# A change to a kernel

A Trainium2 kernel in Tile. Each change is traced through the code before it is run; then its result is given, and at the end why.

## The inputs

From the reference program:

~~~python
D_MODEL = 1024
BATCH = 1
SEQ = 512
DEPTH = 2
CHUNK = 64
Q_BLOCK = 128
A_WIDTH = D_MODEL // 2
CONV_WIDTH = 31
B_WIDTH = D_MODEL // 2
LRU_BLOCKS = 8
LRU_BLOCK_DIM = B_WIDTH // LRU_BLOCKS
LRU_CONV_WIDTH = 4
LRU_C = 8.0
IN_WIDTH = 2 * A_WIDTH + 2 * B_WIDTH
DIFF_HEADS = D_MODEL // 128
DIFF_HEAD_DIM = 64
DIFF_V_DIM = 2 * DIFF_HEAD_DIM
QK_WIDTH = DIFF_HEADS * 2 * DIFF_HEAD_DIM
V_WIDTH = DIFF_HEADS * DIFF_V_DIM
ROPE_THETA = 10000.0
D_FF = ((8 * D_MODEL // 3 + 255) // 256) * 256
LN_EPS = 1e-5
DN_ALPHA = (2 * DEPTH) ** 0.25
DN_BETA = (8 * DEPTH) ** -0.25
N_EVEN = (DEPTH + 1) // 2
N_ODD = DEPTH // 2
NEG_INF = -1e30
HEAD_DIM = 64
H_SB = 4
H_FOX = 4
H_MLA = 4
H_DIL = 4
N_HEADS_OUT = H_SB + H_FOX + H_MLA + H_DIL
D_MIX = N_HEADS_OUT * HEAD_DIM
MLA_Q_LORA = 256
MLA_KV_LORA = 128
MLA_NOPE = 64
MLA_ROPE = 32
MLA_V = HEAD_DIM
DIL_BRANCHES = ((128, 1), (512, 4), (2048, 16))
N_BR = len(DIL_BRANCHES)
N_SB = 3 * H_SB * HEAD_DIM
N_GROUPS = 4
TOP_K = 2
def setup_inputs(seed=0):
    out = dict(first_inputs(seed))
    for name, value in second_inputs(seed + 1).items():
        if name != "x":
            out[name + "_2"] = value
    return out
def setup_inputs(seed=0):
    import zlib
    import numpy as np
    out = dict(_drawn_inputs(seed))
    spreads = {}
    factors = {'even_b_in': 3.58,
     'even_conv_b': 4.077,
     'even_cnorm_g': 5.371,
     'even_cnorm_b': 6.999,
     'even_lru_conv_b': 3.647,
     'even_b_a': 42.303,
     'even_b_x': 33.098,
     'odd_subln_g': 5.683,
     'b_forget_2': 8.0,
     'g_cq_2': 8.0,
     'g_ckv_2': 5.064,
     'g_head_2': 3.994,
     'b_group_2': 23.966,
     'b_expert_2': 8.0}
    for name, (base, spread) in spreads.items():
        noise = np.random.default_rng([zlib.crc32(name.encode()), seed]).standard_normal(out[name].shape)
        drawn = base * np.exp(spread * noise) if base else spread * noise
        out[name] = __import__('jax').numpy.asarray(drawn.astype(out[name].dtype))
    for name, factor in factors.items():
        out[name] = (out[name] * factor).astype(out[name].dtype)
    return out
~~~

## The kernel

This version passes the check below. Parts that the changes do not touch are left out, as marked.

~~~python
import math
from types import SimpleNamespace
from functools import partial
from itertools import cycle
from contextlib import ExitStack, contextmanager, nullcontext
import numpy as np
import concourse.bass as bass
import concourse.tile as tile
from concourse import mybir
from concourse._compat import with_exitstack
F32 = mybir.dt.float32
F32R = mybir.dt.float32r
BF16 = mybir.dt.bfloat16
I32 = mybir.dt.int32
AF = mybir.ActivationFunctionType
ALU = mybir.AluOpType
AX = mybir.AxisListType.X
PSUM = bass.MemoryType.PSUM
DRAM = bass.MemoryType.DRAM
P = 128
T = 512
NT = T // P
D = 1024
KD = D // P
DFF = 2816
ALPHA = math.sqrt(2.0)
LN_EPS = 1e-5
LAMBDA_INIT = 0.8 - 0.6 * math.exp(-0.3)
NEG = -1e30
NE = 16
# ... lines 31 to 36 stand in the diff
DBUF = 24
HELD = 4
PTAPS = 10
L0ORDER = (0, 4, 5, 1, 6, 7, 2, 3)
MIX = dict(mm=2, s=2, t=2, o=2)
DIFF = dict(mm=2, s=2, t=2, o=2)
_COLS = {}
def _cols_layout():
# ... lines 45 to 53 left out
NCOLS = _cols_layout()
_CF = {}
def _consts():
    parts = []
    at = 0
# ... lines 59 to 66 left out
    add("ident", np.eye(P))
# ... lines 68 to 79 left out
    add("iota", np.tile(f[None, :], (P, 1)))
    add("iota_p", p[:, None])
    add("hval", np.tile(np.arange(8)[None, :], (P, 1)))
# ... lines 83 to 86 left out
    c0 = _CF["iota"]
# ... lines 88 to 101 left out
    return np.concatenate(parts, axis=1)
CONSTS = _consts()
class _Net:
    def __init__(self, ctx, tc, a, out):
# ... lines 106 to 116 left out
        self.xs = [self.keep.tile([P, D], F32, name=f"x{i}") for i in range(NT)]
# ... lines 118 to 122 left out
    def load_constants(self):
        nc = self.nc
        self.cols = self.const.tile([P, NCOLS], F32, name="cols")
        nc.scalar.dma_start(self.cols, self.a["cols"])
# ... lines 127 to 130 left out
        nc.vector.tensor_copy(self.identb, self.c("ident"))
        self.ident = self.c("ident")
# ... lines 133 to 150 left out
    def c(self, name):
        o, n = _CF[name]
        return self.cf[:, o:o + n]
# ... lines 154 to 157 left out
    def col(self, name, i=0):
        o = _COLS[name] + i
        return self.cols[:, o:o + 1]
    def uid(self, s):
        self.n += 1
        return f"{s}_{self.n}"
    def banks(self, **bufs):
        free = iter(range(8))
        self.bank = {tag: cycle([next(free) for _ in range(n)]) for tag, n in bufs.items()}
    def ps(self, tag):
        return self.psum.tile([P, T], F32, tag=f"bank{next(self.bank[tag])}", name=self.uid(tag))
    def sm(self, shape, dtype=F32, tag=None, bufs=None):
        tag = tag or "sm" + "x".join(map(str, shape)) + str(dtype)[-4:]
        return self.small.tile(shape, dtype, tag=tag, name=self.uid("sm"), bufs=bufs)
    def split(self, hi, lo, x, eng=None):
        ins = self.nc.scalar.activation(hi, x, AF.Copy)
        self.last_lo = (eng or self.nc.vector).tensor_sub(lo, x, hi)
        return ins
# ... lines 176 to 179 left out
    def ring_tiles(self, pool, raws, parts):
        self.raws = self.raws + [pool.tile([P, 2048], F32, name=self.uid("raw")) for _ in range(raws)]
        self.parts = self.parts + [tuple(pool.tile([P, 2048], F32R, name=self.uid("wpart")) for _ in range(2))
                                   for _ in range(parts)]
        self.at = [0, 0]
    @contextmanager
    def ring_order(self, order, pool=None):
        parts = self.parts
        more = [tuple(pool.tile([P, 2048], F32R, name=self.uid("wmore")) for _ in range(2))] if pool else []
        self.parts, self.at[1] = [(parts + more)[n] for n in order], 0
        yield
        self.parts, self.at[1] = parts, 0
    def after_norm(self, wait=True):
        return self.tc.issue_after(self.ln_end.ins) if wait and self.ln_end else nullcontext()
    def weights(self, ap, kk, meanwhile=None, wait=False, pieces=1):
# ... lines 195 to 198 left out
        pieces = 4 if meanwhile else pieces
        for i in range(pieces):
            cs = slice(i * n // pieces, (i + 1) * n // pieces)
            if meanwhile:
                meanwhile(i)
            self.nc.sync.dma_start(raw[:, cs], ap[:, cs])
            with self.after_norm(wait):
                self.split(hi[:, cs], lo[:, cs], raw[:, cs])
# ... lines 207 to 213 left out
    def stationary(self, w, xT, cols, ps=None, toks=slice(0, T)):
        ps = self.ps("mm") if ps is None else ps
        for k in range(KD):
            self.mm3(ps[:, toks], [t[:, k, cols] for t in w], [t[:, k, toks] for t in xT],
                     k == 0, k == KD - 1)
        return ps
    def stationary_group(self, items, xT, between=(), tags=("mm",) * 4):
        out = [self.ps(t) for _, t in zip(items, tags)]
        for toks in [slice(0, 256), slice(256, T)] if between else [slice(0, T)]:
            for n, (o, (w, cols)) in enumerate(zip(out, items)):
                if between and toks.start == 0 and 1 <= n <= 2:
                    between[n - 1]()
                self.stationary(w, xT, cols, o, toks)
        return out
    def first_group(self, items, xT, rows):
        turn0, turn1, gain = self.late_ln(rows, on_pool=True)
        with self.tc.manual_schedule(engines={self.nc.tensor.engine}):
# ... lines 231 to 233 left out
    def project(self, hT, chunks, kts, scale, tile_major):
        nc = self.nc
        for half in range(2):
# ... lines 237 to 242 left out
            last = half == 1 and tile_major
            order = [(w, i) for i in range(NT) for w in ws] if last else [(w, i) for w in ws for i in range(NT)]
            for (w, k0, kk), i in order:
                if ps[i] is None:
# ... lines 247 to 250 left out
                if k0 + kk == kts:
                    nc.vector.scalar_tensor_tensor(self.xs[i][:, cs], self.xs[i][:, cs], scale, ps[i],
                                                   op0=ALU.mult, op1=ALU.add)
                    if last:
# ... lines 255 to 271 left out
    def ln_rows(self, li, t):
        self.nc.sync.dma_start(t, self.a["rows"][li:li + 1].to_broadcast([P, 2, D]))
        return t[:, 0], t[:, 1]
    def rsqrt(self, v, n):
        self.last_rsqrt = self.nc.gpsimd.tensor_tensor(v, v, self.half[:, :n], op=ALU.pow)
    def ln_scale(self, src, eps):
        nc = self.nc
        st = self.sm([P, 2, 6])
        for h in range(2):
            nc.vector.bn_stats(st[:, h], src[h])
        mv = self.sm([P, 2])
        nc.vector.bn_aggr(mv, st)
# ... lines 284 to 295 left out
    def ln_turned(self, i, li, bufs, bank="s"):
        nc = self.nc
        xT = self.xT
        for h in range(2):
            ps = self.ps(bank)
            for f in range(4):
                nc.tensor.transpose(ps[:, f * P:(f + 1) * P], self.xs[i][:, (4 * h + f) * P:(4 * h + f + 1) * P],
                                    self.ident)
            for f in range(4):
                n, fs = 4 * h + f, slice(f * P, (f + 1) * P)
                g, b = self.col("ln_g", 8 * li + n), self.col("ln_b", 8 * li + n)
# ... lines 307 to 311 left out
            self.last_act = self.split(o[0], o[1], bufs[h].rearrange("p (f t) -> p f t", f=4))
    def finish_ln(self, gen, li, bufs, eps=LN_EPS):
        self.late_li = li
        with self.tc.manual_schedule(engines={self.nc.tensor.engine}):
            for i, *src in gen:
                self.ln_norm(i, eps, *src)
                if 1 <= i < NT - 1:
                    self.ln_turned(i - 1, li, bufs[2 * i - 2:2 * i])
    def route_norm(self, l, li, steps):
        nc = self.nc
        mm = nc.tensor.matmul
        gb = self.ln_rows(li, self.raws[1].rearrange("p (a d) -> p a d", a=2))
        turned, stats = {}, {}
        def turn(i, h):
            ps, buf = self.ps("s"), self.grab()
            for f in range(4):
                fs = slice((4 * h + f) * P, (4 * h + f + 1) * P)
                nc.tensor.transpose(ps[:, f * P:(f + 1) * P], self.xs[i][:, fs], self.ident)
# ... lines 330 to 333 left out
            turned[i, h] = buf
        def logits(i):
            z = self.ps("o")[:, :20]
            for k in range(KD):
                mm(z, lhsT=turned[i, k // 4][:, k % 4 * P:(k % 4 + 1) * P], rhs=self.route_w[:, k, :20],
                   start=k == 0, stop=k == KD - 1)
            self.drop(turned[i, 0], turned[i, 1])
# ... lines 341 to 344 left out
        def norm(i):
# ... lines 346 to 349 left out
            with self.tc.issue_after(self.last_rsqrt.ins):
                nc.gpsimd.tensor_add(x, x, gb[1])
        for i in range(NT):
# ... lines 353 to 356 left out
            if i:
                turn(i - 1, 1)
# ... lines 359 to 362 left out
            turn(i, 0)
# ... lines 364 to 366 left out
        turn(NT - 1, 1)
        logits(NT - 1)
        norm(NT - 1)
    def late_ln(self, buf, bank="s", on_pool=False):
        def turn(i):
# ... lines 372 to 374 left out
        def gain():
            g, b = self.ln_rows(self.late_li, buf)
            eng = self.nc.gpsimd if on_pool else self.nc.vector
            with self.tc.issue_after((self.last_rsqrt if on_pool else self.ln_end).ins):
# ... lines 379 to 381 left out
        return [partial(turn, i) for i in range(2)] + [gain]
    def last_ln(self, gen, g, b, eps):
        nc = self.nc
        def finish(i):
            for cs in [slice(0, D)] if i < 2 else [slice(0, T), slice(T, D)]:
# ... lines 387 to 390 left out
        with self.tc.manual_schedule(engines={nc.tensor.engine, nc.gpsimd.engine, nc.vector.engine}):
# ... lines 392 to 397 left out
    def load_xT(self, g):
        x = self.xs[g]
        self.nc.sync.dma_start(x, self.a["xT"][:, 2 * g * T:(2 * g + 2) * T])
        for h in range(2):
            self.split(self.xT[0][:, 2 * g + h], self.xT[1][:, 2 * g + h], x[:, h * T:(h + 1) * T])
    def load_x(self):
        for i in range(NT):
            self.nc.scalar.dma_start(self.xs[i], self.a["xtok"][:, i * D:(i + 1) * D])
    def ffn(self, l, li):
        nc, tc, a, xT = self.nc, self.tc, self.a, self.xT
        with tc.tile_pool(name=f"ffn{l}", bufs=1) as pool, self.ring_order(((0, 1, 2, 3), (2, 3, 0, 1))[l], pool):
            rows = pool.tile([P, 2, D], F32, name=self.uid("rows"))
            m0 = 0
            for g, n in enumerate(FG):
                hT = [pool.tile([P, n, T], F32R, tag=f"h{i}", name=self.uid("h")) for i in range(2)]
                m = 0
                while m < n:
                    first = g == 0 and m == 0
                    step = 2 if first else 1
                    items = []
                    for j in range(step):
                        w = self.weights(a["gu"][l, m0 + m + j], KD, wait=not first, pieces=1 + first)
                        items += [(w, slice(0, P)), (w, slice(P, 2 * P))]
                    ps = self.first_group(items, xT, rows) if first else self.stationary_group(items, xT)
                    for j in range(step):
                        s = pool.tile([P, T], F32, tag="silu", name=self.uid("silu"), bufs=2)
                        nc.scalar.activation(s, ps[2 * j], AF.Silu)
                        nc.vector.tensor_mul(s, s, ps[2 * j + 1])
                        self.split(hT[0][:, m + j], hT[1][:, m + j], s)
# ... lines 427 to 436 left out
                last = g == len(FG) - 1
                gen = self.project(hT, chunks, n, ALPHA if g == 0 else 1.0, last)
                if last:
                    self.finish_ln(gen, li, [rows[:, n // 2, n % 2 * T:n % 2 * T + T] for n in range(4)])
                else:
                    for _ in gen:
                        pass
                m0 += n
    def conv_lru(self, li):
        nc, tc, a, xT = self.nc, self.tc, self.a, self.xT
        with tc.tile_pool(name="l0", bufs=1) as pool:
# ... lines 448 to 450 left out
            for n, c in enumerate(L0ORDER):
# ... lines 452 to 464 left out
                if c == 7:
                    with tc.manual_schedule(engines={nc.scalar.engine}):
# ... lines 467 to 594 left out
    def diff_attention(self, li):
        nc, tc, a, xT = self.nc, self.tc, self.a, self.xT
        with tc.tile_pool(name="l1", bufs=1) as pool, self.ring_order((2, 3, 0, 1), pool):
# ... lines 598 to 603 left out
            with tc.manual_schedule(engines={nc.tensor.engine}):
# ... lines 605 to 620 left out
                turned = lambda hs: sum((self.diff_turned(heads[h], h, gcol) for h in hs), [])
# ... lines 622 to 624 left out
                last = lambda i: self.out_add(xT, range(4, 8), (14, 15), 0, 1.0, False, [i])
# ... lines 626 to 633 left out
        nc.vector.tensor_reduce(s, pr, axis=AX, op=ALU.add)
# ... lines 635 to 742 left out
        at = []
# ... lines 744 to 748 left out
        for _, _, _, f in sorted(at, key=lambda x: x[:3]):
# ... lines 750 to 761 left out
        for _ in range(4):
# ... lines 763 to 791 left out
    def mixing(self, l, li):
        nc, tc, a, xT = self.nc, self.tc, self.a, self.xT
        small = self.small
        with tc.tile_pool(name=f"mix{l}", bufs=1) as pool, tc.tile_pool(name=f"mixs{l}", bufs=4) as self.small:
# ... lines 796 to 810 left out
            with tc.manual_schedule(engines={tc.nc.tensor.engine}):
# ... lines 812 to 818 left out
                n1 = self.natural(d1)
# ... lines 820 to 851 left out
    def section(self, xT, ids, rope=False, classes=False, first=None):
# ... lines 853 to 888 left out
        for toks in [slice(0, 256), slice(256, T)] if first else [slice(0, T)]:
            for j in range(4):
                if first and toks.start == 0 and 1 <= j <= 2:
                    r.steps.append((0.8, first[j - 1]))
# ... lines 893 to 910 left out
    def exp_rows(self, s, nm, scale, n):
# ... lines 912 to 914 left out
        nc.vector.tensor_reduce(mx, r, axis=AX, op=ALU.max)
# ... lines 916 to 922 left out
    def transposed(self, p, n):
        nc = self.nc
        pt = self.ps("t")
        for c in range(n):
            nc.tensor.transpose(pt[:, c * P:(c + 1) * P], p[:, c * P:(c + 1) * P], self.ident)
        at = self.grab()
# ... lines 929 to 932 left out
        p, at, steps = {}, {}, []
        def s(n):
            p[n] = scores(*units[n])
        def t(n):
            at[n] = self.transposed(*p.pop(n))
# ... lines 938 to 946 left out
    def dilated(self, br, sec):
# ... lines 948 to 958 left out
        def end(h):
# ... lines 960 to 973 left out
        def values(h, at):
# ... lines 975 to 977 left out
            end(h)
# ... lines 979 to 994 left out
        def values2(h, i2, at):
# ... lines 996 to 1002 left out
            if i2:
                end(h)
# ... lines 1005 to 1010 left out
    def natural(self, d):
        nc = self.nc
        buf = self.dram.tile([T, 264], F32, name=self.uid("perm"))
# ... lines 1014 to 1055 left out
    def heads_tile(self, r, out=None):
        r.out = self.outs.pop(0) if out is None else out
        r.o4 = r.out[:, :1024].rearrange("p (i h c) -> p i h c", i=NT, h=4)
    def head_norm(self, o, den, out):
# ... lines 1060 to 1063 left out
        nc.vector.tensor_reduce(ss, sq, axis=AX, op=ALU.add)
        self.drop(buf)
        r = self.sm([P, NT])
        if den is not None:
            nc.vector.reciprocal(r, den)
            for _ in range(2):
# ... lines 1070 to 1072 left out
        if den is not None:
            nc.vector.tensor_mul(ss, ss, r)
        nc.vector.tensor_mul(out, o, ss.unsqueeze(2).to_broadcast([P, NT, 64]))
    def heads_transposed(self, l, g, att, oT):
        nc = self.nc
        def f(kt):
            pt = self.ps("t")
            for i in range(NT):
                c = i * 256 + kt * P
                nc.tensor.transpose(pt[:, i * P:(i + 1) * P], att.out[:, c:c + P], self.ident)
# ... lines 1083 to 1087 left out
    def out_add(self, oT, kts, ids, k0, scale, last, tiles=range(NT)):
        ps = {}
        def f(half, i, n):
# ... lines 1091 to 1095 left out
            if n == len(kts) - 1:
                x = self.xs[i][:, half * T:(half + 1) * T]
                self.nc.vector.scalar_tensor_tensor(x, x, scale, ps[0], op0=ALU.mult, op1=ALU.add)
                if last and i == NT - 1:
# ... lines 1100 to 1139 left out
    def mla_heads(self, l, mla):
# ... lines 1141 to 1143 left out
        def normed(f):
            if f == 0:
                r.cT, r.u = ([self.grab() for _ in range(3)] for _ in range(2))
# ... lines 1147 to 1150 left out
            for i in range(NT):
                nc.tensor.transpose(pt[:, i * P:(i + 1) * P], mla.mt[i][:, f * P:(f + 1) * P], self.ident)
# ... lines 1153 to 1172 left out
        def turned(i):
            for b, dst in zip(qkt[i], (r.qT, r.kT)):
                pt = self.ps("t")
                for h in range(4):
                    nc.tensor.transpose(pt[:96, h * P:(h + 1) * P], b[:, h * 96:(h + 1) * 96], self.ident)
# ... lines 1178 to 1182 left out
        for i in range(NT + 1):
            if i < NT:
                r.steps.append((1.6, partial(project, i)))
            if i:
                r.steps.append((0.9, partial(turned, i - 1)))
        return r
    def rope_rows(self, eng, i, out, x):
        n = x.shape[1]
        cm, sn = (self.c(k)[:, 16 * i:16 * i + 16].unsqueeze(1).to_broadcast([P, n, 16]) for k in ("cosm", "sinm"))
        t = [self.sm([P, n, 16]) for _ in range(4)]
# ... lines 1193 to 1199 left out
    def forget_row(self, l, mla):
        nc = self.nc
        pt = self.ps("t")
        for i in range(NT):
            nc.tensor.transpose(pt[:4, i * P:(i + 1) * P], mla.mt[i][:, 416:420], self.ident)
        bufs = [self.grab() for _ in range(3)]
        y, e, c = (b[:4] for b in bufs)
        nc.vector.tensor_scalar(y, pt[:4], self.cols[:4, _COLS["b_forget"] + l:_COLS["b_forget"] + l + 1], None,
# ... lines 1208 to 1215 left out
        mla.crow = cp = self.pool.tile([96, T], BF16, tag="cp", name=self.uid("cp"))
# ... lines 1217 to 1223 left out
    def softmax_heads(self, sec, q, k, scale, row, end):
# ... lines 1225 to 1228 left out
        def scores(h, i):
# ... lines 1230 to 1232 left out
            if row is not None:
                mm(s[:, :n], lhsT=self.mask("sel")[:96, h * P:(h + 1) * P], rhs=row.crow[:, :n], start=False, stop=False)
            mm(s[:, i * P:n], lhsT=self.identb, rhs=self.mask("m_causal"), start=False, stop=True)
            if (h, i) == (3, NT - 1):
                end()
# ... lines 1238 to 1254 left out
    def stick_breaking(self, sec):
# ... lines 1256 to 1260 left out
        def scores(u):
# ... lines 1262 to 1265 left out
            s = ss[u] = self.ps("st"[u % 2])
# ... lines 1267 to 1305 left out
            if 0 <= u - skew < len(units):
                n = NT - units[u - skew][1]
                r.steps.append((0.21 * n * (n + 1) / 2, partial(sums, u - skew)))
            if 0 <= u - skew - 1 and units[u - skew - 1][1] == 0:
                r.steps.append((0.7, partial(values, units[u - skew - 1][0])))
        return r
    def moe(self, l, li, last):
        nc, tc = self.nc, self.tc
# ... lines 1314 to 1320 stand in the diff
            more = [self.pool.tile([P, D], F32, name=self.uid("raw")) for _ in range(6)]
            self.halves += halves[2:] + more + halves[:2]
            tile_ = lambda shape, dt, name: self.pool.tile(shape, dt, name=self.uid(name))
            self.gT, self.hT = ([tile_([P, k, P], F32R, name) for _ in range(2)] for k, name in ((KD, "gT"), (4, "hT")))
            self.h, self.y = tile_([P, T], F32, "hm"), tile_([P, D], F32, "ym")
            with tc.tile_pool(name=f"route{l}", bufs=1) as rp:
                self.route(rp)
            free = self.xT
            for c in range(2):
                self.parts.append([t[:, 4 * c:4 * c + 4].rearrange("p k n -> p (k n)") for t in free])
            with tc.tile_pool(name=f"last{l}", bufs=1) as rp:
                self.last_rows = rp.tile([P, 2, D], F32, name="rows") if last else None
                self.moe_blocks(li)
        self.raws, self.parts = ring
        with tc.tile_pool(name=f"combine{l}", bufs=1) as pool:
            eps = LN_EPS / ALPHA ** 2
            if last:
                self.last_ln(self.combine(), self.last_rows[:, 0], self.last_rows[:, 1], eps)
            else:
                self.finish_ln(self.combine(), li, [pool.tile([P, T], F32, name=self.uid("turn")) for _ in range(4)], eps)
# ... lines 1341 to 1347 left out
    def moe_fetch(self, q, e=None):
        m, c = self.CHUNKS[q // 2]
        w = self.a[m][self.l, 0:1, c] if e is None else self.a[m][self.l, bass.ds(e, 1), c]
        n = q % 2 * D
        self.nc.sync.dma_start(self.halves[q], w[:, :, n:n + D].rearrange("e p n -> (e p) n"))
    def moe_split(self, q, eng=None):
        n = q % 2 * D
        self.split(*[t[:, n:n + D] for t in self.parts[q // 2]], self.halves[q], eng)
# ... lines 1356 to 1409 stand in the diff
        def replace_first(qs):
            replace(qs, b + 1, *will)
        p1, p3, py = self.ps("mm"), [self.ps("mm"), self.ps("o")], [self.ps("mm") for _ in range(2)]
        h, hT, y, gT = self.h, self.hT, self.y, self.gT
        cs = [slice(0, 256), slice(256, T)]
        pt = self.ps("t")
        def up(p, i, k, cols=slice(0, T)):
            self.mm3(p[:, cols], [t[:, k] for t in gT], [w[:, cols] for w in self.moe_part(i + k // 4, k % 4)],
                     k == 0, k == KD - 1)
        def turn(n):
            for f in (2 * n, 2 * n + 1):
                nc.tensor.transpose(pt[:, f * P:(f + 1) * P], h[:, f * P:(f + 1) * P], self.ident)
        def parts(n):
            self.split(hT[0][:, 2 * n:2 * n + 2], hT[1][:, 2 * n:2 * n + 2],
# ... lines 1424 to 1435 left out
        if last:
# ... lines 1437 to 1446 left out
        if last:
            S = self.moe_part(0, 0)[0].rearrange("p (i t) -> p i t", i=NT)
            for i in range(NT):
                nc.vector.tensor_scalar(S[:, i], self.c("iota"), self.last_tok[:, i:i + 1], None, op0=ALU.is_equal)
            add(0, 1)
        else:
            will = self.moe_turns(b)
            replace_first([0, 1])
        for k in range(KD):
            up(p3[1], 2, k, cs[1])
            if k == 5:
                turn(0)
                parts(0)
        gate(1)
# ... lines 1461 to 1467 stand in the diff
        replace([11])
        for n, ps in enumerate(turned):
            self.split(*[t[:, 4 * n:4 * n + 4] for t in gT], ps)
        down(1, 0)
        if last:
            add(4, 5)
            self.bank["mm"] = cycle((4, 5, 6, 7, 0, 1, 2, 3))
            self.ym = [[self.ps("mm") for _ in range(2)] for _ in range(NT)]
            y = [t.rearrange("p (c k) t -> p c (k t)", c=2) for t in gT]
            for c in range(2):
                down(c, 1)
                self.split(y[0][:, c], y[1][:, c], py[c])
            for c in range(2):
                for i in range(NT):
                    for n in range(2):
                        nc.tensor.matmul(self.ym[i][c], lhsT=S[:, i], rhs=y[n][:, c], start=n == 0, stop=n == 1)
            add(6, 7)
            return
        for c in range(2):
            down(c, 1)
            nc.scalar.activation(y[:, c * T:(c + 1) * T], py[c], AF.Copy)
            if c == 0:
                replace_first([2, 3])
        nc.gpsimd.indirect_dma_start(out=self.yd, in_=y, in_offset=None, bounds_check=2 * T - 1, oob_is_err=False,
                                     out_offset=bass.IndirectOffsetOnAxis(ap=self.sidx[:, b:b + 1], axis=0))
    def route(self, pool):
        nc = self.nc
        v = nc.vector
        t = lambda shape, dt=F32, pool=pool: pool.tile([P] + list(shape), dt, name=self.uid("rt"))
        bc = lambda x, n, shape: x.unsqueeze(n).to_broadcast([P] + list(shape))
        mm = nc.tensor.matmul
        counts = t([9, NE], BF16)
        v.memset(counts, 0.0)
        with self.tc.manual_schedule(engines={nc.sync.engine}):
            for i, qs in enumerate(((), (2, 3), (4, 5), range(6, 12))):
                nc.sync.dma_start(self.xd[i * P:(i + 1) * P, :], self.xs[i])
# ... lines 1504 to 1506 left out
        fw = bc(self.c("firstw"), 1, [20, 4])
        def first_max(x):
            m, q, mark = t([20]), t([20]), t([20, 4])
            v.tensor_reduce(m, x, axis=AX, op=ALU.max)
            v.tensor_tensor(mark, x, bc(m, 2, [20, 4]), op=ALU.is_equal)
            v.tensor_mul(mark, mark, fw)
            v.tensor_reduce(q, mark, axis=AX, op=ALU.max)
            v.tensor_tensor(mark, mark, bc(q, 2, [20, 4]), op=ALU.is_equal)
# ... lines 1515 to 1517 left out
        m1, mark, place = first_max(lg)
        og = place[:, :, 0]
        rest = t([20, 4])
        v.scalar_tensor_tensor(rest, mark, -3e38, lg, op0=ALU.mult, op1=ALU.add)
        v.tensor_mul(A[:, 0], bc(og, 3, [NT, 4, 4]), place[:, :, 1:])
        m2, _, place = first_max(rest)
        v.tensor_mul(A[:, 1], bc(og, 3, [NT, 4, 4]), place[:, :, 1:])
        A = A.rearrange("p c i g e -> p c (i g e)")
        v.tensor_add(counts[:, 4:8].rearrange("p i e -> p (i e)"), A[:, 0], A[:, 1])
        before = self.ps("mm")[:, :80]
# ... lines 1528 to 1530 left out
        before = before.rearrange("p (i e) -> p i e", e=NE)
        ge, ds, d = t([NT, 4]), t([NT, 4]), t([NT])
        v.tensor_sub(ge, lg.rearrange("p (i r) c -> p i r c", i=NT)[:, :, 0], bc(m1[:, :, 0], 2, [NT, 4]))
        v.tensor_sub(ds, m2[:, :, 1:], m1[:, :, 1:])
        v.tensor_mul(ds, ds, og)
        v.tensor_reduce(d, ds, axis=AX, op=ALU.add)
        nc.scalar.activation(ge, ge, AF.Exp)
        last = nc.scalar.activation(d, d, AF.Exp)
        with self.tc.issue_after(last.ins):
            nc.scalar.preload_act_table_set("silu_and_others")
        r0, first = t([NT]), self.y[:, :T].rearrange("p (i s) -> p i s", i=NT)
        with self.tc.manual_schedule(engines={v.engine, nc.tensor.engine}):
            v.tensor_scalar(r0, counts[:, 4:8, 0], -float(T), float(T), op0=ALU.mult, op1=ALU.add)
            v.tensor_add(r0, r0, before[:, :NT, 0])
            v.tensor_tensor(first, bc(self.c("iota"), 1, [NT, P]), bc(r0, 2, [NT, P]), op=ALU.is_equal)
            def tokens(h):
                ps = self.ps("s")
                for f in range(4):
                    fs = slice((4 * h + f) * P, (4 * h + f + 1) * P)
                    for i in range(NT):
                        mm(ps[:, f * P:(f + 1) * P], lhsT=self.xs[i][:, fs], rhs=first[:, i], start=i == 0, stop=i == NT - 1)
                return partial(self.split, *[g[:, 4 * h:4 * h + 4] for g in self.gT], ps.rearrange("p (f t) -> p f t", f=4))
            split = [tokens(0)]
            nb, end, one, st = (t([NE]) for _ in range(4))
            v.memset(one, 1.0)
            cmp = t([NE, 4])
            v.tensor_tensor(cmp, bc(before[:, NT], 2, [NE, 4]), bc(self.c("some"), 1, [NE, 4]), op=ALU.is_ge)
            v.tensor_reduce(nb, cmp, axis=AX, op=ALU.add)
# ... lines 1559 to 1564 stand in the diff
            v.tensor_mul(tmp[0], A4, bc(before[:, :NT], 1, [2, NT, NE]))
            v.tensor_mul(tmp[1].rearrange("p c i e -> p (c i) e"), A4.rearrange("p c i e -> p (c i) e"), bc(st, 1, [8, NE]))
            v.tensor_reduce(rk, tmp[0].rearrange("p c i e -> p (c i) e"), axis=AX, op=ALU.add)
            v.tensor_reduce(bs, tmp[1].rearrange("p c i e -> p (c i) e"), axis=AX, op=ALU.add)
            cmp = t([8, 3])
            v.tensor_tensor(cmp, bc(rk, 2, [8, 3]), bc(self.c("full"), 1, [8, 3]), op=ALU.is_ge)
# ... lines 1571 to 1626 stand in the diff
        buf = self.grab()
        self.route_w = buf[:, :320].rearrange("p (k e) -> p k e", k=KD)
        self.route_sum, b_route = buf[:, 320:360], buf[:, 360:380]
        nc.sync.dma_start(b_route, self.a["b_route"][l:l + 1, :].to_broadcast([P, 20]))
        for n, name in enumerate(("ln_g", "ln_b")):
            o, w = _COLS[name] + 8 * li, self.route_w[:, :, 20 * n:20 * n + 20]
            nc.sync.dma_start(w, self.a["w_route"][l].rearrange("p (k e) -> p k e", k=KD))
            nc.vector.tensor_mul(w, w, self.cols[:, o:o + KD].unsqueeze(2).to_broadcast([P, KD, 20]))
        ps = self.ps("o")[:, :40]
        for k in range(KD):
            nc.tensor.matmul(ps, lhsT=self.negones, rhs=self.route_w[:, k], start=k == 0, stop=k == KD - 1)
        nc.vector.tensor_scalar(self.route_sum[:, :20], ps[:, :20], -1.0, None, op0=ALU.mult)
        nc.vector.tensor_sub(self.route_sum[:, 20:], b_route, ps[:, 20:])
        self.halves = [self.raws[0][:, n * D:(n + 1) * D] for n in range(2)]
# ... lines 1641 to 1677 stand in the diff
    usual = dict(mm=4, s=2, t=1, o=1)
    def part(k, f, banks=usual):
        if True:
            n.banks(**banks)
            f()
            if stop == k:
                [f() for f in n.late_ln(n.ring.tile([P, 2, D], F32, name="rows"))]
    n.late_ln, late = lambda *x, **k: 3 * [lambda *x: setattr(n, 'hold', False)], n.late_ln
    if stop is not None and stop > 100:
        l = 0
        if stop > 101:
# ... lines 1689 to 1693 left out
            n.last_act = n.split(n.parts[0][0][:, :1], n.parts[0][1][:, :1], n.xs[0][:, 1:2])
# ... lines 1695 to 1719 left out
def _layout(i):
# ... lines 1721 to 1724 left out
    o["xtok"] = x.reshape(NT, P, D).transpose(1, 0, 2).reshape(P, NT * D)
# ... lines 1726 to 1743 left out
    for l in range(2):
        both = np.concatenate([i["ffn_w_gate"][l], i["ffn_w_up"][l]], axis=1)
# ... lines 1746 to 1762 left out
    both = np.concatenate([i["w_group_2"], i["w_expert_2"]], axis=2)
    o["w_route"] = np.stack([_b_chunk(w, 0, 8, 0, 20) for w in both])
    o["b_route"] = np.concatenate([i["b_group_2"], i["b_expert_2"]], axis=1)
    o["w_uqkv"] = np.stack([np.concatenate([_b_chunk(w, 0, 2, 0, 384), wk], axis=1)
                            for w, wk in zip(i["w_uq_2"], i["w_ukv_2"])])
    cols = np.zeros((P, NCOLS), np.float32)
    def put(name, v, at=0):
        v = v.reshape(-1, P).T
        cols[:, _COLS[name] + at:_COLS[name] + at + v.shape[1]] = v
# ... lines 1772 to 1785 left out
    for l in range(2):
        cols[:4, _COLS["b_forget"] + l] = i["b_forget_2"][l]
# ... lines 1788 to 1794 left out
    o["cols"] = cols
    o["rows"] = np.stack(rows).reshape(-1, 2, D)
    return {k: np.ascontiguousarray(v, np.float32) for k, v in o.items()}
def kernel(**inputs):
# ... lines 1799 to 1805 left out
    out = nc.dram_tensor("out_0_dram", (T, D), F32, kind="ExternalOutput").ap()
# ... lines 1807 to 1809 left out
    return r.results[0]["out_0_dram"].reshape(1, T, D)
~~~

## The check

Each version is built for the chip and then run in the instruction-level simulator with its race detector on. The run must end, and the outputs must be finite and agree with the reference within bounds. A version can fail by a data race, a semaphore race, a deadlock, NaN or inf, wrong values, a read of memory that it has not written, or a refusal by the build. The simulator fills memory that was never written with NaN and refuses most reads of bytes that still belong to an earlier tile. Tile gives a tile its slot at its first write; tiles of one tag take their slots in the order in which the code first writes them, while other ready work may be reordered; a deadlock over slots is found when the kernel is built.

## Change 1, to the kernel above

~~~diff
--- before.py
+++ after.py
@@ -31,6 +31,7 @@
 DE = 512
 MAXB = NE + 7
 SUREB = 8
+FIRST = MAXB + 1
 FG = (7, 7, 8)
 RAW, PARTS = 2, 3
 NBUF = 15
@@ -1314,7 +1315,7 @@
         self.xd = self.dram.tile([T, D], F32, name=self.uid("xd"))
         self.yd = self.dram.tile([2 * T, D], F32, name=self.uid("yd"))
         with tc.tile_pool(name=f"moe{l}", bufs=1) as self.pool:
-            self.xg = [self.pool.tile([P, D], F32, name=self.uid("xg")) for _ in range(2)]
+            self.xg = self.pool.tile([P, D], F32, name=self.uid("xg"))
             ring = self.raws, self.parts
             self.ring_tiles(self.pool, 1, 1)
             halves = [r[:, n * D:(n + 1) * D] for r in self.raws[1:] for n in range(2)]
@@ -1356,54 +1357,54 @@
     def moe_part(self, i, k):
         return [t[:, k * T:(k + 1) * T] for t in self.parts[i]]
     def on_sync(self, name, b):
-        o = {"expert": 0, "after": MAXB + 1, "fetch": 3 * MAXB + 3}[name] + b
+        o = {"after": 1, "fetch": 3}[name] * (FIRST + 2) + b
         return self.nc.sync.value_load(self.tab[0:1, o:o + 1], min_val=0, max_val=NE - 1)
     def moe_turns(self, b):
-        o = 2 * MAXB + 2 + b
+        o = 2 * (FIRST + 2) + b
         e = mybir.EngineType
         return (self.nc.values_load(self.tab[0:1, o:o + 1], engines=(e.Activation, e.DVE), min_val=0, max_val=1),
                 self.on_sync("fetch", b))
     def moe_gather(self, b):
-        if b < MAXB:
-            self.nc.gpsimd.indirect_dma_start(out=self.xg[b % 2], out_offset=None, in_=self.xd,
-                                              in_offset=bass.IndirectOffsetOnAxis(ap=self.gidx[:, b:b + 1], axis=0))
-    def moe_turned(self, b):
+        self.nc.gpsimd.indirect_dma_start(out=self.xg, out_offset=None, in_=self.xd,
+                                          in_offset=bass.IndirectOffsetOnAxis(ap=self.gidx[:, b:b + 1], axis=0))
+    def moe_turned(self):
         for h in range(2):
             ps = self.ps("s")
             for f in range(4):
                 self.nc.tensor.transpose(ps[:, f * P:(f + 1) * P],
-                                         self.xg[b % 2][:, (4 * h + f) * P:(4 * h + f + 1) * P], self.ident)
+                                         self.xg[:, (4 * h + f) * P:(4 * h + f + 1) * P], self.ident)
             yield ps.rearrange("p (f t) -> p f t", f=4)
     def moe_blocks(self, li):
         nc, tc = self.nc, self.tc
         with tc.manual_schedule():
-            e = self.on_sync("after", 0)
+            e = self.on_sync("after", FIRST)
             for q in range(4):
                 self.moe_fetch(q, e)
-            for b in range(MAXB - 1):
-                if b == 1:
-                    if self.last_rows is not None:
-                        self.ln_rows(li, self.last_rows)
-                    nblk = nc.values_load(self.tab[0:1, 4 * MAXB + 4:], min_val=SUREB, max_val=MAXB)
-                with (tc.If(nblk > b + 1) if b + 1 >= SUREB else nullcontext()):
-                    self.moe_block(b)
-            self.moe_block(None)
+            self.moe_block(0)
+            if self.last_rows is not None:
+                self.ln_rows(li, self.last_rows)
+            nblk = nc.values_load(self.tab[0:1, 4 * (FIRST + 2):], min_val=SUREB, max_val=MAXB)
+            def blocks(n):
+                with tc.If(nblk > MAXB - n):
+                    if n > 1:
+                        blocks(n - 1)
+                    self.moe_block(n)
+            blocks(MAXB - SUREB)
+            for b in range(MAXB - SUREB + 1, MAXB):
+                self.moe_block(b)
     def moe_block(self, b):
         nc, tc = self.nc, self.tc
-        last = b is None
-        if last:
-            e = mybir.EngineType
-            was, fetch_was = nc.values_load(self.last_turn[0:1, :], engines=(e.Activation, e.DVE), min_val=0, max_val=1), None
-        else:
-            self.moe_gather(b + 2)
-            was, fetch_was = self.moe_turns(b - 1) if b else (None, None)
+        first, last = b == 0, b == MAXB - 1
+        was, fetch_was = (None, None) if first else self.moe_turns(b - 1)
+        if first:
+            b = FIRST
         def replace(qs, at=b, turn=was, fetch=fetch_was):
-            with (tc.If(turn > 0) if at != 0 else tc.issue_after(self.routed.ins)):
+            with (tc.If(turn > 0) if turn is not None else tc.issue_after(self.routed.ins)):
                 for q in qs:
-                    if at != 0 or q > 5:
+                    if turn is not None or q > 5:
                         self.moe_split(q)
             if not last:
-                with (tc.If(fetch > 0) if at else nullcontext()):
+                with (tc.If(fetch > 0) if fetch is not None else nullcontext()):
                     e = self.on_sync("after", at)
                     for q in qs:
                         self.moe_fetch(q, e)
@@ -1461,7 +1462,9 @@
         replace([10, 9])
         if last:
             add(2, 3)
-        turned = [] if last else list(self.moe_turned(b + 1))
+        turned = [] if last else list(self.moe_turned())
+        if b + 2 < MAXB or first:
+            self.moe_gather(b if first else b + 2)
         down(0, 0)
         turn(1)
         parts(1)
@@ -1559,6 +1562,10 @@
             v.tensor_scalar(nb[:, 0:1], nb[:, 0:1], 1.0, None, op0=ALU.max)
             v.tensor_tensor_scan(end, one, nb, 0.0, op0=ALU.mult, op1=ALU.add)
             v.tensor_sub(st, end, nb)
+            shift, cols = t([1]), t([MAXB + 2])
+            v.tensor_scalar(shift, end[:, NE - 1:], -1.0, float(MAXB), op0=ALU.mult, op1=ALU.add)
+            v.tensor_copy(cols, self.c("iota")[:, :MAXB + 2])
+            v.tensor_scalar(cols[:, MAXB:], self.c("iota")[:, 1:3], shift, None, op0=ALU.add)
             A4 = A.rearrange("p c (i e) -> p c i e", i=NT)
             tmp = [self.h[:, 128 * n:128 * n + 128].rearrange("p (c i e) -> p c i e", c=2, i=NT) for n in range(2)]
             rk, bs, hi = t([8]), t([8]), t([8])
@@ -1571,56 +1578,53 @@
             v.tensor_reduce(hi, cmp, axis=AX, op=ALU.add)
             v.tensor_add(bs, bs, hi)
             v.scalar_tensor_tensor(rk, hi, -128.0, rk, op0=ALU.mult, op1=ALU.add)
-            BV, L = t([8, 3, MAXB], BF16), t([8, P], BF16)
+            v.tensor_scalar(cmp[:, :, 0], bs, 0.5, shift, op0=ALU.is_ge, op1=ALU.mult)
+            v.tensor_add(bs, bs, cmp[:, :, 0])
+            nc_ = MAXB + 2
+            BV, L = t([8, 3, nc_], BF16), t([8, P], BF16)
             B = BV[:, :, 2]
-            v.tensor_tensor(B, bc(bs, 2, [8, MAXB]), bc(self.c("iota")[:, :MAXB], 1, [8, MAXB]), op=ALU.is_equal)
+            v.tensor_tensor(B, bc(bs, 2, [8, nc_]), bc(cols, 1, [8, nc_]), op=ALU.is_equal)
             v.tensor_scalar(BV[:, :, 0], B, self.c("iota_p"), None, op0=ALU.mult)
-            v.tensor_mul(BV[:, :, 1], B, bc(self.c("hval"), 2, [8, MAXB]))
+            v.tensor_mul(BV[:, :, 1], B, bc(self.c("hval"), 2, [8, nc_]))
             for h in range(2):
                 c = slice(4 * h, 4 * h + 4)
                 v.tensor_tensor(L[:, c], bc(self.c("iota"), 1, [4, P]), bc(rk[:, c], 2, [4, P]), op=ALU.is_equal)
             pi = self.ps("mm")
-            n = 3 * MAXB
+            n = 3 * nc_
             for ci in range(8):
                 mm(pi[:, :n], lhsT=L[:, ci], rhs=BV[:, ci].rearrange("p a b -> p (a b)"), start=ci == 0, stop=ci == 7)
             split.append(tokens(1))
-            self.route_table(t, bc, nb, end, one, st, split[0])
+            self.route_table(t, bc, nb, end, one, st, shift, split[0])
             gs, s, gates = t([NT]), t([NT]), self.gates
             v.tensor_reduce(gs, ge, axis=AX, op=ALU.add)
             v.tensor_scalar(s, d, 1.0, None, op0=ALU.add)
             v.scalar_tensor_tensor(s, s, ALPHA, gs, op0=ALU.mult, op1=ALU.mult)
             v.reciprocal(gates[:, 0], s)
             v.tensor_mul(gates[:, 1], gates[:, 0], d)
-            sv, ch, pc = t([MAXB]), t([MAXB]), t([3, MAXB])
+            sv, ch, pc = t([nc_]), t([nc_]), t([3, nc_])
             v.tensor_copy(pc, pi[:, :n].rearrange("p (a b) -> p a b", a=3))
             v.scalar_tensor_tensor(sv, pc[:, 1], 128.0, pc[:, 0], op0=ALU.mult, op1=ALU.add)
             v.tensor_scalar(ch, sv, 511.5, -512.0, op0=ALU.is_ge, op1=ALU.mult)
-            self.gidx, self.sidx = t([MAXB], I32, self.pool), t([MAXB], I32, self.pool)
+            self.gidx, self.sidx = t([nc_], I32, self.pool), t([nc_], I32, self.pool)
             v.tensor_add(self.gidx, sv, ch)
             v.tensor_scalar(ch, pc[:, 2], -4096.0, 4096.0, op0=ALU.mult, op1=ALU.add)
             v.tensor_add(sv, sv, ch)
-            self.moe_gather(1)
+            self.moe_gather(MAXB)
             v.tensor_copy(self.sidx, sv)
             split[1]()
             self.routed = self.last_lo
             for q in range(2, 6):
                 self.moe_split(q, nc.gpsimd)
-            blocks = end[:, NE - 1:]
-            self.last_tok, at = t([NT], F32, self.pool), t([1], I32, self.pool)
-            v.tensor_scalar(ch, self.c("iota")[:, :MAXB], 1.0, blocks, op0=ALU.add, op1=ALU.is_equal)
-            v.tensor_mul(ch, ch, sv)
-            sl, tok = t([1]), t([1])
-            v.tensor_reduce(sl, ch, axis=AX, op=ALU.add)
-            v.tensor_copy(at, sl)
-            v.tensor_scalar(tok, sl, 511.5, -512.0, op0=ALU.is_ge, op1=ALU.mult)
-            v.scalar_tensor_tensor(tok, sl, 0.5, tok, op0=ALU.add, op1=ALU.add)
+            self.last_tok, at, tok = t([NT], F32, self.pool), sv[:, MAXB - 1:MAXB], t([1])
+            v.tensor_scalar(tok, at, 511.5, -512.0, op0=ALU.is_ge, op1=ALU.mult)
+            v.scalar_tensor_tensor(tok, at, 0.5, tok, op0=ALU.add, op1=ALU.add)
             v.tensor_scalar(self.last_tok, self.c("some"), -1.0, tok, op0=ALU.mult, op1=ALU.add)
-            v.tensor_scalar(bs, bs, 1.0, blocks, op0=ALU.add, op1=ALU.is_equal)
+            v.tensor_scalar(bs, bs, MAXB - 1.0, None, op0=ALU.is_equal)
             v.tensor_mul(bs, bs, gates[:, :2].rearrange("p c i -> p (c i)"))
             v.tensor_add(gates[:, 2], bs[:, :NT], bs[:, NT:])
         nc.gpsimd.memset(self.y, 0.0)
         nc.gpsimd.indirect_dma_start(out=self.yd, in_=self.y, in_offset=None, bounds_check=2 * T - 1, oob_is_err=False,
-                                     out_offset=bass.IndirectOffsetOnAxis(ap=at, axis=0))
+                                     out_offset=bass.IndirectOffsetOnAxis(ap=self.sidx[:, MAXB - 1:MAXB], axis=0))
     def moe_first(self, l, li):
         nc = self.nc
         self.l = l
@@ -1641,37 +1645,35 @@
         for q in range(2):
             self.moe_fetch(q)
             self.moe_split(q)
-    def route_table(self, t, bc, nb, end, one, st, meanwhile):
+    def route_table(self, t, bc, nb, end, one, st, shift, meanwhile):
         v = self.nc.vector
         nz, cz = t([NE]), t([NE])
         v.tensor_scalar(nz, nb, 0.5, None, op0=ALU.is_ge)
         v.tensor_tensor_scan(cz, one, nz, 0.0, op0=ALU.mult, op1=ALU.add)
-        n1 = MAXB + 1
-        cmp, eb, self.tab = self.y[:, T:T + n1 * NE].rearrange("p (a b) -> p a b", b=NE), t([4, n1]), t([4 * n1 + 1], I32, self.pool)
-        row = bc(self.c("iota")[:, :n1], 2, [n1, NE])
-        started = t([n1])
-        v.tensor_tensor(cmp, bc(end, 1, [n1, NE]), row, op=ALU.is_le)
+        n = FIRST + 2
+        cmp, eb, self.tab = self.y[:, T:T + n * NE].rearrange("p (a b) -> p a b", b=NE), t([4, n]), t([4 * n + 1], I32, self.pool)
+        block, started = t([n]), t([n])
+        v.tensor_scalar(block[:, :FIRST], self.c("iota")[:, :FIRST], shift, 0.0, op0=ALU.subtract, op1=ALU.max)
+        v.tensor_copy(block[:, FIRST:], self.c("iota")[:, :2])
+        row = bc(block, 2, [n, NE])
+        v.tensor_tensor(cmp, bc(end, 1, [n, NE]), row, op=ALU.is_le)
         v.tensor_reduce(eb[:, 0], cmp, axis=AX, op=ALU.add)
-        v.tensor_tensor(cmp, bc(st, 1, [n1, NE]), row, op=ALU.is_le)
-        v.tensor_mul(cmp, cmp, bc(nz, 1, [n1, NE]))
+        v.tensor_tensor(cmp, bc(st, 1, [n, NE]), row, op=ALU.is_le)
+        v.tensor_mul(cmp, cmp, bc(nz, 1, [n, NE]))
         v.tensor_reduce(started, cmp, axis=AX, op=ALU.add)
         meanwhile()
-        v.tensor_tensor(cmp, bc(cz, 1, [n1, NE]), bc(started, 2, [n1, NE]), op=ALU.is_le)
+        v.tensor_tensor(cmp, bc(cz, 1, [n, NE]), bc(started, 2, [n, NE]), op=ALU.is_le)
         v.tensor_reduce(eb[:, 1], cmp, axis=AX, op=ALU.add)
-        v.tensor_tensor(eb[:, 2, :MAXB], eb[:, 0, 1:], eb[:, 0, :MAXB], op=ALU.not_equal)
-        v.tensor_scalar(cmp[:, :MAXB, 0], self.c("iota")[:, 1:n1], end[:, NE - 1:], None, op0=ALU.is_lt)
-        v.tensor_mul(eb[:, 2, :MAXB], eb[:, 2, :MAXB], cmp[:, :MAXB, 0])
-        v.scalar_tensor_tensor(eb[:, 3, :MAXB], eb[:, 1, 1:], NE - 0.5, eb[:, 2, :MAXB], op0=ALU.is_lt, op1=ALU.mult)
+        m = n - 1
+        v.tensor_tensor(eb[:, 2, :m], eb[:, 0, 1:], eb[:, 0, :m], op=ALU.not_equal)
+        v.tensor_scalar(cmp[:, :m, 0], block[:, 1:], end[:, NE - 1:], None, op0=ALU.is_lt)
+        v.tensor_mul(eb[:, 2, :m], eb[:, 2, :m], cmp[:, :m, 0])
+        v.scalar_tensor_tensor(eb[:, 3, :m], eb[:, 1, 1:], NE - 0.5, eb[:, 2, :m], op0=ALU.is_lt, op1=ALU.mult)
         v.tensor_scalar(eb[:, :2], eb[:, :2], NE - 1.0, None, op0=ALU.min)
-        v.tensor_copy(self.tab[:, :2 * n1], eb[:, :2].rearrange("p a b -> p (a b)"))
+        v.tensor_copy(self.tab[:, :2 * n], eb[:, :2].rearrange("p a b -> p (a b)"))
         for r in (2, 3):
-            v.tensor_copy(self.tab[:, r * n1:(r + 1) * n1 - 1], eb[:, r, :MAXB])
-        v.tensor_copy(self.tab[:, 4 * n1:], end[:, NE - 1:])
-        v.tensor_scalar(started[:, :MAXB], self.c("iota")[:, :MAXB], 2.0, end[:, NE - 1:], op0=ALU.add, op1=ALU.is_equal)
-        v.tensor_mul(started[:, :MAXB], started[:, :MAXB], eb[:, 2, :MAXB])
-        v.tensor_reduce(nz[:, :1], started[:, :MAXB], axis=AX, op=ALU.add)
-        self.last_turn = t([1], I32, self.pool)
-        v.tensor_copy(self.last_turn, nz[:, :1])
+            v.tensor_copy(self.tab[:, r * n:r * n + m], eb[:, r, :m])
+        v.tensor_copy(self.tab[:, 4 * n:], end[:, NE - 1:])
 @with_exitstack
 def tile_net(ctx: ExitStack, tc: tile.TileContext, a: dict, out: bass.AP, stop=None):
     n = _Net(ctx, tc, a, out)
~~~

### Trace

1. The hunks in order, without judgement.
 - Constants: `FIRST = MAXB + 1`. With `NE = 16`, MAXB = 23 and FIRST = 24.
 - `moe`: `self.xg` becomes one [P, 1024] fp32 tile instead of two.
 - `on_sync`, `moe_turns`: rows of `self.tab` become FIRST + 2 = 26 wide.
 - `moe_gather`, `moe_turned`: use the single `xg`, with the column taken from the argument.
 - `moe_blocks`: block 0 first, then nested Ifs, then a sure tail. `moe_block`: `b = FIRST` on the first call.
 - In `moe_block`, the gather moves behind `moe_turned`.
 - `route`: new `shift`, `cols`. Index arrays are 25 columns wide, `bs` is turned into slots, and `last_tok` comes from column 22.
 - `route_table`: 26 entries by `block`; `last_turn` is removed.

2. Table sizes. `tab` is `t([4 * n + 1], I32, self.pool)` with n = 26, so 105 words: expert 0..25, after 26..51, turn 52..77, fetch 78..103, count at 104. The offset `{"after": 1, "fetch": 3}[name] * (FIRST + 2) + b` gives 26 + b and 78 + b. The count is read at `4 * (FIRST + 2)` = 104. `cmp` occupies `self.y[:, T:T + 416]`, columns 512 to 927 of 1024, apart from `first` in `self.y[:, :T]`. Turn entry 25 (word 77) and fetch entry 25 (word 103) stay unwritten. The reads are `moe_turns(b - 1)` for slots up to 21 and `moe_turns(b)` for slots up to 21 or 24, so neither word is read. Closed.

3. Does `block` name the right block for each slot? `shift` = 23 − end. For end = 8, shift = 15: `block[j] = max(j − 15, 0)` gives slots 0..15 → 0, 16 → 1, 22 → 7, 23 → 8. `block[24]` = 0 and `block[25]` = 1. For end = 23, shift = 0 and slot j is block j. Turn entry 24 compares entries 25 and 24, i.e. blocks 1 and 0. Turn entry 15 at end = 8 compares slots 16 and 15, also blocks 1 and 0. Those are the transitions the code needs.

4. Which blocks run? `blocks(15)` opens If(nblk > 8), and the recursion reaches `blocks(1)` under If(nblk > 22). At nblk = 8 no If body runs, and slots 16..22 follow block 0: 8 blocks. At nblk = 9, slot 15 runs first, which is block 15 − 14 = 1. At nblk = 23, slots 1..22 run. Ascending order holds because the inner call precedes `self.moe_block(n)`. The least count, 8, follows from 1024 assignments in blocks of 128. Closed.

5. Replacement of weights. On the first call `turn` and `fetch` are None, so `at` = 24 and `after` entry 24 is block 0's. `replace_first` calls `replace(qs, b + 1, *will)` with b = 24, so `at` = 25, block 1's entry, and `will` = entries 24. A middle call at end = 8, b = 17, has `was` from entry 16 (blocks 1→2) and `will` from 17 (2→3). The last call, b = 22, has `was` from entry 21 and fetches nothing, since `if not last` is false. This also covers the removed `last_turn`.

6. Single `xg`: can a gather overwrite rows still being turned? `turned = [] if last else list(self.moe_turned())` issues all eight transposes that read `xg`, and the gather follows it in program order, so Tile records a write after those reads. The next block's transposes read after the gather. The route's `self.moe_gather(MAXB)` is the first writer. This access is ordered.

7. What do the columns hold? `bs` gains `shift` where `bs >= 0.5`: block 0 keeps 0, block k ≥ 1 becomes k + shift. `cols[0:23]` is 0..22. `v.tensor_scalar(cols[:, MAXB:], self.c("iota")[:, 1:3], shift, None, op0=ALU.add)` makes `cols[23]` = 1 + shift and `cols[24]` = 2 + shift. Hence column 0 is block 0, column 23 block 1, column 24 block 2, column 22 the last block. Both `gidx` and `sidx` derive from the same `sv`.

8. Gathers against those columns. The route gathers column 23, block 1. The first call gathers `b if first`, column 24, block 2. Slot shift + 1 gathers column shift + 3, block 3. Slot 20 gathers 22, the last. The token order is right throughout.

9. Scatters against those columns. The unchanged line at the end of `moe_block` is `out_offset=bass.IndirectOffsetOnAxis(ap=self.sidx[:, b:b + 1], axis=0)`. On the first call, `if first: b = FIRST` has run, so the column is 24. Question: does column 24 of `sidx` hold block 0's destinations? By step 7 it holds those of block 2; block 0's are in column 0. No printed line sets `b` back, and no other printed line reads `sidx` column 0. So block 0's results go to block 2's rows of `yd`.

10. What follows. Block 2's own scatter, from slot shift + 2, later writes those rows with its own values, so they end right. Block 0's rows receive no write. The only other fill of `yd` is the zero write through `self.sidx[:, MAXB - 1:MAXB]`, which covers only the last block's rows. `yd` is a fresh DRAM tile per layer: `self.yd = self.dram.tile([2 * T, D], ...)`. The combine lines are left out, but the zero fill of the last block's rows indicates that every row is read and weighted by the gates. Block 0's rows then hold the simulator's NaN.

11. Could block 0 be empty? `v.tensor_scalar(nb[:, 0:1], nb[:, 0:1], 1.0, None, op0=ALU.max)` forces a block for expert 0 even with no token. With 512 tokens and two choices each over two layers, expert 0 without any token in both layers is unlikely, though the routing data is not printed.

12. Remaining places. `pi[:, :75]` fits a bank. `last_tok` uses `sv[:, 22:23]`, and `bs == 22` selects the last block, consistent with `shift`; block 0 cannot be 22. The new scalar pointers are [P, 1] fp32 in SBUF, legal for VectorE. A row of `BV` is 75 bf16 values holding at most 127, exact.

13. Weighing. Ordering, table entries and gathers hold; the one fault is the scatter column of the first block, present on every schedule. The forecast is that rows of `yd` for expert 0's first tokens stay unwritten and are carried as NaN into the combine. Finite wrong values would need that DRAM to hold numbers, which the check's fill contradicts.

Verdict before the run: it produces NaN or inf (chance of passing: 8 in 100).

### Result

The version produced NaN or inf.

~~~text
NonfiniteError: yd_1145_11451 has 12288 nan elements, 9.375%
~~~

## Trying a fix

Step 9 found it: `self.sidx[:, b:b + 1]` reads column 24. The NaN elements of `yd_1145_11451`, 12288 = 12 rows of 1024, are 9.375% of 128 rows: likely one read by the combine. The scatter alone needs column 0; tables and gather keep `FIRST`.

~~~diff
--- before.py
+++ after.py
@@ -1493,5 +1493,5 @@
                 replace_first([2, 3])
         nc.gpsimd.indirect_dma_start(out=self.yd, in_=y, in_offset=None, bounds_check=2 * T - 1, oob_is_err=False,
-                                     out_offset=bass.IndirectOffsetOnAxis(ap=self.sidx[:, b:b + 1], axis=0))
+                                     out_offset=bass.IndirectOffsetOnAxis(ap=self.sidx[:, b % FIRST:b % FIRST + 1], axis=0))
     def route(self, pool):
         nc = self.nc
~~~

`b % FIRST` is 0 for 24 and leaves slots 1 to 21 alone, so block 0 scatters through its own column and block 2's rows are written once. No tile, register or instruction is added. The remaining risk is a second fault hidden behind the NaN, in the left-out combine lines or the order of the single `xg`; the printed tables and columns agree for every block count, so a pass is likely. Chance of passing: 88 in 100.

The patched version passed the check.

The run confirms that scattering block 0 through column 0 of `sidx` removes the NaN and that no other failure was hidden behind it on the check's inputs; the patched version was not run on a chip. The patch cures the fault and gives up nothing: the single `xg`, the nested Ifs and the 26-entry table stay. The try's remark on the combine's read rests on left-out lines. The block counts that the inputs did not draw remain untested.

## Why change 1 failed

The rule comes from the code: gathers may use columns 23 and 24 because they prefetch blocks 1 and 2, but a scatter needs the current block's column. In the kernel before the change the same scatter line was protected because b was 0 in the first call. A chip would be harmed too (not run): the code leaves those rows holding whatever DRAM held, and they are read.

The trace in hindsight. The forecast before the first run was right. Step 9 decided it, and the patched version, which changes only the scatter's column, bears it out.

Step 10 rested on left-out combine lines for the read of every row of `yd`. The message confirms that unwritten rows of `yd` are read; that every row is read stays an inference. Step 11 guessed that expert 0 receives tokens; the NaN rows, gone once block 0 scatters through its own column, settle that block 0 was not empty in the layer reported. The recounts hold: 105 words in `tab`, 25 index columns, and slots 16 to 22 after block 0 when nblk is 8.

To carry over. When a change renumbers a loop variable for one special trip, check each later use of that variable: table lookups and prefetches may want the new number while the output scatter still wants the old one.
